# A change to a kernel

A Trainium2 kernel in raw Bass. Each change is traced through the code before it is run; then its result is given, and at the end why.

## The inputs

From the reference program:

~~~python
D_MODEL = 1024
BATCH = 1
SEQ = 1024
DEPTH = 1
PLE_DIM = 256
MIX_WIDTH = D_MODEL
POOL_WIDTH = MIX_WIDTH // 2
POOL_WINDOWS = (2, 4, 8, 16)
N_POOL_GROUPS = len(POOL_WINDOWS)
POOL_GROUP = POOL_WIDTH // N_POOL_GROUPS
HEAD_DIM = 64
ATTN_WIDTH = MIX_WIDTH - POOL_WIDTH
N_Q_HEADS = ATTN_WIDTH // HEAD_DIM
N_KV_HEADS = 2
GQA_GROUP = N_Q_HEADS // N_KV_HEADS
KV_WIDTH = N_KV_HEADS * HEAD_DIM
IN_WIDTH = POOL_WIDTH + ATTN_WIDTH + 2 * KV_WIDTH
WINDOW = 128
BLOCK = 128
D_FF = 4 * D_MODEL
LN_EPS = 1e-5
DEEPNORM_ALPHA = (2 * DEPTH) ** 0.25
DEEPNORM_BETA = (8 * DEPTH) ** -0.25
NEG_INF = -1e30
CHUNK = 64
N_PREV_CHUNKS = 8
BAND = (N_PREV_CHUNKS + 1) * CHUNK
H_A = 8
H_B = 8
W_A = H_A * HEAD_DIM
W_B = H_B * HEAD_DIM
W_MIX = W_A + W_B
W_IN = 3 * W_MIX
REL_CLIP = 128
SB_BLOCK = 128
D_FF_2 = 2816
CONV_WIDTH = 3
N_MOD = 6
EPS = 1e-6
_drawn_inputs = setup_inputs
def setup_inputs(seed=0):
    out = dict(first_inputs(seed))
    for name, value in second_inputs(seed + 1).items():
        if name != "x":
            out[name + "_2"] = value
    return out
def setup_inputs(seed=0):
    import zlib
    import numpy as np
    out = dict(_drawn_inputs(seed))
    spreads = {}
    factors = {'attn_sinks': 8.0, 'ln1_b': 2.676, 'b_ple_gate': 8.0, 'conv_b_2': 5.569}
    for name, (base, spread) in spreads.items():
        noise = np.random.default_rng([zlib.crc32(name.encode()), seed]).standard_normal(out[name].shape)
        drawn = base * np.exp(spread * noise) if base else spread * noise
        out[name] = __import__('jax').numpy.asarray(drawn.astype(out[name].dtype))
    for name, factor in factors.items():
        out[name] = (out[name] * factor).astype(out[name].dtype)
    return out
~~~

## The kernel

This version passes the check below. Parts that the changes do not touch are left out, as marked.

~~~python
import concourse.bass as bass
from concourse import mybir
from contextlib import ExitStack
F32 = mybir.dt.float32
F32R = mybir.dt.float32r
I32 = mybir.dt.int32
ALU = mybir.AluOpType
ACT = mybir.ActivationFunctionType
ds = bass.ds
P = 128
D = 1024
S = 1024
KT = D // P
RT = S // P
HB = 512
# ... lines 16 to 18 left out
QSCALE = 0.125
DFF = 4096
DFF2 = 2816
W1 = 2
WA = 5
# ... lines 24 to 38 left out
        rows, at = [], list(loads)
# ... lines 40 to 45 left out
        per = [at[0] - loads[0], at[1] - loads[1]]
# ... lines 47 to 53 left out
SEG = stream_table()
class Chain:
    def __init__(self, eng, sem):
        self.eng, self.sem, self.base, self.n, self.at = eng, sem, 0, 0, None
    def enter(self, i, per):
        self.base += self.n
        self.at, self.per, self.n = i, per, 0
    def leave(self, times):
        assert self.n == self.per, (self.n, self.per)
        self.base, self.at, self.n = self.base + times * self.per, None, 0
    def link(self, ins):
        ins.then_inc(self.sem, 1)
        self.n += 1
        if self.at is None:
            self.eng.wait_ge(self.sem, self.base + self.n)
        else:
# ... lines 70 to 77 stand in the diff
    out = out[0]
    ctx = ExitStack()
    with ctx:
        ctx.enter_context(nc.allow_non_contiguous_dma("per-feature vectors go to partitions"))
        def sem(name):
            return ctx.enter_context(nc.semaphore(name))
# ... lines 84 to 88 left out
        def place(name, shape, dt, at):
            return nc.alloc_sbuf_tensor_at(name, shape, dt, offset=at)
        KB = 1024
        R_T = region(64 * KB)
        R_A = region(32 * KB)
        R_H = region(32 * KB)
        R_M = region(32 * KB)
        R_S = region(20 * KB)
        R_W = region(10 * KB)
        R_B = region(26 * KB)
# ... lines 99 to 103 left out
        actT_hi = place("actT_hi", [P, KT, S], F32R, R_T)
        actT_lo = place("actT_lo", [P, KT, S], F32R, R_T + 32 * KB)
        acc = place("acc", [P, RT, D], F32, R_A)
        ypool = place("ypool", [P, 4, S], F32, R_A)
        o1 = place("o1", [P, RT, HB], F32, R_A + 16 * KB)
        hid_hi = place("hid_hi", [P, 4, S], F32R, R_H)
        hid_lo = place("hid_lo", [P, 4, S], F32R, R_H + 16 * KB)
        rows2 = place("rows2", [P, RT, D], F32, R_H)
# ... lines 112 to 124 stand in the diff
        evac = place("evac", [P, 2, S], F32, R_B)
        row_a = place("row_a", [P, D], F32, R_B + 8 * KB)
# ... lines 127 to 140 left out
        prob1 = place("prob1", [P, 2, 2 * P], F32, R_B + 8 * KB)
        pT1_hi = place("pT1_hi", [P, 2, 2 * P], F32R, R_B + 10 * KB)
        pT1_lo = place("pT1_lo", [P, 2, 2 * P], F32R, R_B + 12 * KB)
        NA = WA * P
        prob2 = place("prob2", [P, 2, NA], F32, R_B)
        pT2_hi = place("pT2_hi", [P, 2, NA], F32R, R_B + 5 * KB)
        pT2_lo = place("pT2_lo", [P, 2, NA], F32R, R_B + 10 * KB)
        bias2 = place("bias2", [P, 2, NA], F32, R_B + 15 * KB)
        bias_up = place("bias_up", [P, 2, NA], F32, R_B + 20 * KB)
        logit = place("logit", [P, 3, HB], F32, R_B)
# ... lines 151 to 159 left out
        ident = small("ident", [P, P])
# ... lines 161 to 192 left out
        wcnt_i = small("wcnt_i", [P, 16], I32)
# ... lines 194 to 199 stand in the diff
        w_ready = sem("w_ready")
        tile_done = sem("tile_done")
        m_rows = sem("m_rows")
        t_free = sem("t_free")
        x_used = sem("x_used")
        m_free = sem("m_free")
# ... lines 206 to 211 stand in the diff
        setup = sem("setup")
# ... lines 213 to 220 left out
        v_done = sem("v_done")
        s_done = sem("s_done")
        nm_ready = sem("nm_ready")
        p_ready = sem("p_ready")
        pt_done = sem("pt_done")
        pt_hi_s = sem("pt_hi_s")
        pt_lo_s = sem("pt_lo_s")
        pv_done = sem("pv_done")
# ... lines 229 to 238 left out
        o_done = sem("o_done")
# ... lines 240 to 262 left out
        bias_rdy = sem("bias_rdy")
        b_s = sem("b_s")
        b_l = sem("b_l")
# ... lines 266 to 273 left out
        b_pv = sem("b_pv")
# ... lines 275 to 279 left out
        TILE = {n: SEG[n]["tile"] for n in SEG}
        CH = {n: SEG[n]["chunk"] for n in SEG}
        UN = {n: SEG[n]["unit"] for n in SEG}
# ... lines 283 to 287 left out
        BSTEPS = [(hh, hf, kt) for hh in range(2) for hf in range(2) for kt in range(4 * hf + 3, -1, -1)]
        NB = len(BSTEPS)
# ... lines 290 to 295 stand in the diff
            w_in_t = w_in.rearrange("(k p) n -> p k n", p=P)
# ... lines 297 to 299 left out
            in2_t = w_in2.rearrange("(k p) n -> p k n", p=P)
            up_t = w_up.rearrange("(k p) n -> p k n", p=P)
            def raw_k(slot, a, b):
                return raw[:, slot, a * P:b * P].rearrange("p (k n) -> p k n", n=P)
# ... lines 304 to 329 left out
            with sp.Fori(0, SEG["ff"]["n"]) as i:
                for c, (u, slot, _, _) in enumerate(SEG["ff"]["rows"]):
# ... lines 332 to 334 left out
                    else:
                        sp.dma_start(raw[:, slot, 0:D], w_ff2[ds((i * 4 + (c - 4)) * P, P), :]).then_inc(raw_in[slot], 16)
            with sp.Fori(0, SEG["gate"]["n"]) as i:
                for c, (u, slot, _, _) in enumerate(SEG["gate"]["rows"]):
# ... lines 339 to 350 stand in the diff
            def up_units(name, i, i0):
                nh = sum(r_[0] == "S" for r_ in SEG[name]["rows"]) // 2
                for c, (u, slot, _, _) in enumerate(SEG[name]["rows"]):
                    room(name, None if isinstance(i, int) else i, c)
                    if u == "S":
                        col = i * (4 * P) + ((c // 2) * P + (c % 2) * DFF2 + i0 * 4 * P)
# ... lines 357 to 364 left out
        def _(pool):
# ... lines 366 to 404 left out
            def split(name, i, c):
                seg = SEG[name]
                u, slot, load, t = seg["rows"][c]
                g, size = UN[name] + c, (10 * P if name == "gate" else 8 * P)
                at = 0 if i is None else i
                def val(per, base):
                    return base if i is None else at * per + base
                pool.wait_ge(raw_in[slot], val(seg["per"][slot], load))
                if u == "M":
# ... lines 414 to 428 stand in the diff
                src = raw[:, slot, 0:size]
                nk = size // P
                pool.tensor_tensor(hi.rearrange("p (k n) -> p k n", n=P), src.rearrange("p (k n) -> p k n", n=P),
                                   ones[:, :].unsqueeze(1).to_broadcast([P, nk, P]), ALU.mult).then_inc(split_hi, 1)
# ... lines 433 to 438 stand in the diff
                else:
                    with pool.Fori(0, SEG[name]["n"]) as i:
# ... lines 441 to 443 left out
        def _(pe):
            pe.wait_ge(consts, 1)
            def passes(out_ap, a_hi, a_lo, b_hi, b_lo, start, stop, check=False):
                pe.matmul(out_ap, a_hi, b_hi, start=start, stop=False, skip_group_check=check)
                pe.matmul(out_ap, a_hi, b_lo, start=False, stop=False, skip_group_check=check)
                return pe.matmul(out_ap, a_lo, b_hi, start=False, stop=stop, skip_group_check=check)
# ... lines 450 to 466 left out
            def tile(i, per_u, u, per_t, t, rows=None):
                pe.wait_ge(w_ready, i * per_u + (u + 1))
                if not isinstance(i, int) or t + per_t * i >= 2:
                    pe.wait_ge(t_free, i * per_t + (t - 1))
                if rows is not None:
                    pe.wait_ge(m_free, i * 8 + rows)
                tile_mm(t % 2).then_inc(tile_done, 1)
# ... lines 474 to 489 left out
            def pool_mix(g):
# ... lines 491 to 494 left out
                for half in range(2):
                    last = passes(pt[:, half, :], pwr_hi[:, g, :], pwr_lo[:, g, :],
# ... lines 497 to 531 stand in the diff
                        last = passes(pt[:, hh, qt * 64:(qt + 1) * 64], pT_hi[:, s % 2, j * P:(j + 1) * P],
                                      pT_lo[:, s % 2, j * P:(j + 1) * P], v_hi[:, kt, 64 * hh:64 * hh + 64],
# ... lines 534 to 542 stand in the diff
                outputs(15)
            pe.wait_ge(tp_lo, TPJ["x"] + 16)
            for t in range(6):
                tile(0, 0, t, 0, t)
                if t == 5:
# ... lines 548 to 561 stand in the diff
                    pe.wait_ge(w_ready, u + 4 * c + 4)
                    for r in range(RT):
# ... lines 564 to 628 left out
                gate_back(i, 1)
# ... lines 630 to 640 stand in the diff
                    if hh:
                        pe.wait_ge(bias_cp, i * 4 + (2 * pp + hh))
                    for c0 in range(0, NA, HB):
                        c1 = min(c0 + HB, NA)
# ... lines 645 to 660 stand in the diff
                    hh, hf, kt = BSTEPS[s]
# ... lines 662 to 669 stand in the diff
                    _, n, co = bcols(hf, kt)
# ... lines 671 to 674 left out
                    last = pe.matmul(o, tri[:, which, :], sp_lo[:, s % 2, 0:n], start=False, stop=True,
                                     skip_group_check=True)
                    if sm is not None:
                        last.then_inc(sm, 1)
# ... lines 679 to 684 stand in the diff
                        last = passes(pt[:, hh, qt * 64:(qt + 1) * 64], wt_hi[:, s % 2, j * P:(j + 1) * P],
                                      wt_lo[:, s % 2, j * P:(j + 1) * P], v_hi[:, kt, 64 * hh:64 * hh + 64],
                                      v_lo[:, kt, 64 * hh:64 * hh + 64], s % 12 == 0 and j == 0, False, True)
                    last.then_inc(b_pv, 1)
                scores(0)
# ... lines 690 to 695 stand in the diff
                            sums_of(s - 2, 1, None)
                    if 1 <= s <= NB:
                        at(b_sp, s)
# ... lines 699 to 712 stand in the diff
            pe.wait_ge(gb_rows, 2)
# ... lines 714 to 732 left out
        def _(act):
# ... lines 734 to 769 left out
            def tile_out(i, per, t, buf, func=ACT.Copy, **kw):
                act.wait_ge(tile_done, i * per + (t + 1))
                if not isinstance(i, int) or t + per * i >= 2:
                    act.wait_ge(x_used, i * per + (t - 1))
                act.activation(buf[:, t % 2, :], pd[:, t % 2, :], func, **kw).then_inc(t_free, 1)
# ... lines 775 to 777 left out
            for t in range(5):
                tile_out(0, 0, t, evac_att)
                if t:
                    act.wait_ge(pool_mm, t)
# ... lines 782 to 788 stand in the diff
                    act.activation(prob[:, s % 2, 0:n], prob[:, s % 2, 0:n], ACT.Exp, bias=nmx[:, s:s + 1],
                                   accum_out=den[:, s:s + 1]).then_inc(p_ready, 1)
                def parts(s):
                    n = (min(s % 8, W - 1) + 1) * P
# ... lines 793 to 813 stand in the diff
            for g in range(4):
                act.activation(actT_hi[:, g, :], ypool[:, g, :], ACT.Copy).then_inc(yp_hi, 1)
# ... lines 816 to 854 left out
            def row_squares(n0):
# ... lines 856 to 858 left out
                act.wait_ge(sq_done, n0 + RT)
                act.activation(rms[:, 0:8], ssq[:, 0:8], ACT.Sqrt, bias=eps[:, 1:2], scale=1.0 / D)\
                    .then_inc(ss_done, 1)
# ... lines 862 to 890 stand in the diff
                    if s < NB:
                        n = cols(s)
# ... lines 893 to 899 stand in the diff
                        act.activation(logit[:, (s - 2) % 3, 0:n], logit[:, (s - 2) % 3, 0:n], ACT.Exp)\
                            .then_inc(b_w, 1)
                    if s < NB:
                        n = cols(s)
                        at(b_t, s + 1)
                        act.activation(soft[:, s % 2, 0:n], soft[:, s % 2, 0:n], ACT.Exp).then_inc(b_exp, 1)
# ... lines 906 to 917 stand in the diff
# ... lines 918 to 959 left out
        def _(dve):
            ch = Chain(dve, vchain)
            link = ch.link
            def split(hi, lo, src, sem_):
                link(dve.tensor_copy(hi, src))
                dve.tensor_tensor(lo, src, hi.bitcast(F32), ALU.subtract).then_inc(sem_, 1)
# ... lines 966 to 990 left out
            for g in range(4):
# ... lines 992 to 1005 left out
                dve.sem_inc(x_used, 1)
                if g:
# ... lines 1008 to 1027 stand in the diff
                    if sinks is None:
                        dve.tensor_scalar(nmx[:, s:s + 1], mx[:, s:s + 1], -1.0, None, ALU.mult)\
                            .then_inc(nm_ready, 1)
                    else:
                        h = sinks + 4 * (s // 8)
                        dve.tensor_scalar(nmx[:, s:s + 1], mx[:, s:s + 1], sink[:, h:h + 1], -1.0,
                                          ALU.max, ALU.mult).then_inc(nm_ready, 1)
# ... lines 1035 to 1047 stand in the diff
                    link(dve.tensor_tensor(den[:, :], den[:, :], sden[:, :], ALU.add))
                link(dve.reciprocal(rinv[:, :], den[:, :]))
                for hh in range(2):
                    last = dve.tensor_tensor(o_out(hh), pt[:, hh, :].rearrange("p (r c) -> p r c", c=64),
# ... lines 1052 to 1062 stand in the diff
                    .then_inc(yp_lo, 1)
# ... lines 1064 to 1162 left out
            def scaled_rows(n, rd):
                dve.wait_ge(ss_done, n)
                link(dve.reciprocal(rinv[:, 0:8], rms[:, 0:8]))
                for r in range(RT):
                    last = dve.tensor_scalar(rows2[:, r, :], acc[:, r, :], rinv[:, r:r + 1], None, ALU.mult)
# ... lines 1168 to 1196 stand in the diff
                    return n, co, kt >= 4 * hf, 2 + (hh * 2 + hf) % 2
                for s in range(NB + 2):
                    if s >= 2:
                        n, co, onto, bank = geo(s - 2)
                        lg = logit[:, (s - 2) % 3, 0:n]
                        at(b_c, s - 1)
                        ins = dve.tensor_tensor(lg, lg, pt[:, bank, co:co + n], ALU.subtract)
                        if onto:
                            link(ins)
                            ins = dve.tensor_tensor(lg[:, 0:P], lg[:, 0:P], drop[:, :], ALU.add)
# ... lines 1207 to 1221 left out
                    if s >= 2:
                        z = s - 2
# ... lines 1224 to 1240 stand in the diff
                col = 16 + n if n < 8 else 40 + n - 8
# ... lines 1242 to 1251 left out
            def gated_row(r, row_gate, gt, mf, sem_wait):
                sem_wait()
                dve.wait_ge(m_free, mf)
# ... lines 1255 to 1260 stand in the diff
                    gated_row(r, row_a, gated1, 8 * ch_ + r, lambda: dve.wait_ge(m_rows, 8 * ch_ + r + 1))
# ... lines 1262 to 1266 left out
            def up_tiles(name, i, nh):
                for j in range(nh):
                    dve.wait_ge(x_used, i * 8 + (TILE[name] + 2 * j))
                    for v in range(2):
# ... lines 1271 to 1278 left out
                        ins = dve.scalar_tensor_tensor(out=y[:, 2:S], in0=u[:, 0:S - 2], scalar=cw[:, 0, ds(f, 1)],
# ... lines 1280 to 1330 left out
~~~

## The check

Each version is built for the chip and then run in the instruction-level simulator with its race detector on. The run must end, and the outputs must be finite and agree with the reference within bounds. A version can fail by a data race, a semaphore race, a deadlock, NaN or inf, wrong values, a read of memory that it has not written, or a refusal by the build. The simulator fills memory that was never written with NaN and refuses most reads of bytes that still belong to an earlier tile.

## Change 1, to the kernel above

~~~diff
--- before.py
+++ after.py
@@ -70,8 +70,7 @@
             self.eng.wait_ge(self.sem, self.at * self.per + (self.base + self.n))
 def build(nc, x, p, w_in, w_pool, pool_scale, attn_sinks, w_out, ln1_g, ln1_b, w_ff1, w_ff2,
           ln2_g, ln2_b, w_ple, w_ple_gate, b_ple_gate, c_2, w_ada_2, b_ada_2, w_in_2, rel_rev,
-          g_a_2, g_b_2, w_out_2, w_up_2, conv_w_2, conv_b_2, w_down_2, final_g_2, out,
-          stop=99):
+          g_a_2, g_b_2, w_out_2, w_up_2, conv_w_2, conv_b_2, w_down_2, final_g_2, out):
     x, p, w_in, w_pool, w_out = x[0], p[0, 0], w_in[0], w_pool[0], w_out[0]
     w_ff1, w_ff2, w_ple, w_ple_gate = w_ff1[0], w_ff2[0], w_ple[0], w_ple_gate[0]
     w_ada, w_in2, w_out2, w_up, w_down = w_ada_2[0], w_in_2[0], w_out_2[0], w_up_2[0], w_down_2[0]
@@ -112,13 +111,16 @@
         p_rows = place("p_rows", [P, RT, 256], F32, R_H + 8 * KB)
         mv_hi = place("mv_hi", [P, 4, D], F32R, R_M)
         mv_lo = place("mv_lo", [P, 4, D], F32R, R_M + 16 * KB)
-        q_hi = place("q_hi", [P, S], F32R, R_M)
-        q_lo = place("q_lo", [P, S], F32R, R_M + 4 * KB)
-        k_hi = place("k_hi", [P, S], F32R, R_M + 8 * KB)
-        k_lo = place("k_lo", [P, S], F32R, R_M + 12 * KB)
-        v_hi = place("v_hi", [P, RT, P], F32R, R_M + 16 * KB)
-        v_lo = place("v_lo", [P, RT, P], F32R, R_M + 20 * KB)
+        def qkv_set(name, q_at, kv_at):
+            return dict(
+                q=(place(f"q_hi{name}", [P, S], F32R, q_at), place(f"q_lo{name}", [P, S], F32R, q_at + 4 * KB)),
+                k=(place(f"k_hi{name}", [P, S], F32R, kv_at), place(f"k_lo{name}", [P, S], F32R, kv_at + 4 * KB)),
+                v=(place(f"v_hi{name}", [P, RT, P], F32R, kv_at + 8 * KB),
+                   place(f"v_lo{name}", [P, RT, P], F32R, kv_at + 12 * KB)))
+        att1 = [qkv_set("1a", R_M, R_H + 8 * KB), qkv_set("1b", R_H + 24 * KB, R_H + 8 * KB)]
+        att2 = [qkv_set("2a", R_M, R_M + 8 * KB), qkv_set("2b", R_A, R_A + 8 * KB)]
         evac_att = place("evac_att", [P, 2, S], F32, R_M + 24 * KB)
+        v_cols = place("v_cols", [P, S], F32, R_A + 24 * KB)
         st_hi = place("st_hi", [P, 2, 10, P], F32R, R_S)
         st_lo = place("st_lo", [P, 2, 10, P], F32R, R_S + 10 * KB)
         raw = place("raw", [P, 2, 10 * P], F32, R_W)
@@ -194,6 +196,8 @@
         assert top[0] <= nc.sbuf_usable_end, top[0]
         pd = ctx.enter_context(nc.psum_tensor("pd", [P, 2, 2 * HB], F32))
         pt = ctx.enter_context(nc.psum_tensor("pt", [P, 4, HB], F32))
+        x_mid = nc.dram_tensor("x_mid", [S, D], F32).ap()
+        ptT = pt[:, 2:4, :].rearrange("p a b -> p (a b)")
         ext = nc.dram_tensor("rel_ext", [8, 768], F32)
         raw_in = [sem("raw_in0"), sem("raw_in1")]
         split_hi = sem("split_hi")
@@ -206,6 +210,11 @@
         tp_done = sem("tp_done")
         tp_hi = sem("tp_hi")
         tp_lo = sem("tp_lo")
+        jb_done = sem("jb_done")
+        jb_hi = sem("jb_hi")
+        jb_lo = sem("jb_lo")
+        mid_out = sem("mid_out")
+        mid_in = sem("mid_in")
         x_in = sem("x_in")
         x_back = [sem(f"x_back{r}") for r in range(RT)]
         consts = sem("consts")
@@ -290,6 +299,25 @@
         def bcols(hf, kt):
             q0 = max(kt * P, hf * HB)
             return q0, (hf + 1) * HB - q0, q0 - hf * HB
+        JOBS1 = [("Q", 0), ("Q", 1)]
+        JOBS2 = [("V", 0), ("V", 1), ("Q", 0), ("Q", 1), ("K", 0), ("K", 1), ("T", 0), ("T", 1)]
+        NJ1, NJ2, NL2 = len(JOBS1), len(JOBS2), 6
+        def job_plan(jobs, before, steps, total):
+            work = [(e, kind, half, k) for e, (kind, half) in enumerate(jobs) if kind != "T" for k in range(KT)]
+            parts = [[] for _ in range(total)]
+            rest = work[before:]
+            for g, w in enumerate(rest):
+                parts[g * steps // len(rest)].append(w)
+            for e, (kind, half) in enumerate(jobs):
+                if kind == "T":
+                    parts[total - 2 + half].append((e, kind, half, KT - 1))
+            return work[:before], parts
+        PLAN1 = job_plan(JOBS1, 0, 14, 16)
+        PLAN_A = job_plan(JOBS2, KT, 14, 16)
+        PLAN_B = job_plan(JOBS2, 0, 21, NB)
+        PLAN_ALONE = job_plan(JOBS2, 0, 14, 16)
+        def ended(part):
+            return [(e, kind, half) for e, kind, half, k in part if k == KT - 1]
         block = ctx.enter_context(nc.Block())
         @block.sync
         def _(sp):
@@ -339,12 +367,15 @@
                     room("gate", i, c)
                     sp.dma_start(raw_k(slot, 0, 8), gate_t[:, :, ds((i * 2 + c) * P, P)]).then_inc(raw_in[slot], 16)
                     sp.dma_start(raw_k(slot, 8, 10), ple_t[:, :, ds((i * 2 + c) * P, P)]).then_inc(raw_in[slot], 16)
+            sp.wait_ge(x_used, TILE["in2a"])
+            for r in range(RT):
+                sp.dma_start(x_mid[r * P:(r + 1) * P, :], acc[:, r, :]).then_inc(mid_out, 16)
             for name, base in (("in2a", 0), ("in2b", 1536)):
                 with sp.Fori(0, SEG[name]["n"]) as i:
                     for c, (u, slot, _, _) in enumerate(SEG[name]["rows"]):
                         room(name, i, c)
-                        col = i * (2 * P) + (base + (c // 3) * P + (c % 3) * 512)
-                        sp.dma_start(raw_k(slot, 0, 8), in2_t[:, :, ds(col, P)]).then_inc(raw_in[slot], 16)
+                        at = (base + (c + 2) % 3 * 512) // P + c // 3
+                        sp.dma_start(raw_k(slot, 0, 8), in2_t[:, :, ds((i * 2 + at) * P, P)]).then_inc(raw_in[slot], 16)
             for c, (u, slot, _, _) in enumerate(SEG["out2"]["rows"]):
                 room("out2", None, c)
                 sp.dma_start(raw[:, slot, 0:D], w_out2[c * P:(c + 1) * P, :]).then_inc(raw_in[slot], 16)
@@ -414,15 +445,20 @@
                     m = c - sum(r_[0] != "M" for r_ in seg["rows"])
                     j, ch = m % 4, CH[name] + m // 4
                     if name == "out" and m == 0:
-                        pool.wait_ge(pv_done, 64)
+                        pool.wait_ge(s_done, 48)
                     if name == "out2" and m == 0:
-                        pool.wait_ge(b_pv, 4 * NB)
+                        pool.wait_ge(b_pv, 3 * NB)
                     if j == 0 and ch > 0:
                         pool.wait_ge(m_rows, val(8, 8 * ch))
                     hi, lo = mv_hi[:, j, :], mv_lo[:, j, :]
                 else:
                     T = TILE[name] + t
-                    if i is not None or T >= 2:
+                    if name in ("in2a", "in2b"):
+                        w = T - TILE["in2a"] - 2
+                        pool.wait_ge(jb_done, val(2 * NJ2, 4 * NJ1 + NJ2 * (w // 3) + 2 * (w % 3) + 2))
+                    elif name == "in" and T >= 8:
+                        pool.wait_ge(jb_done, NJ1 * (T - 7))
+                    elif i is not None or T >= 2:
                         pool.wait_ge(tile_done, val(seg["tiles"], T - 1))
                     hi = st_hi[:, T % 2, 0:size // P, :].rearrange("p k n -> p (k n)")
                     lo = st_lo[:, T % 2, 0:size // P, :].rearrange("p k n -> p (k n)")
@@ -433,6 +469,8 @@
                 pool.wait_ge(split_hi, val(seg["units"], g + 1))
                 pool.tensor_tensor(lo, src, hi.bitcast(F32), ALU.subtract).then_inc(w_ready, 1)
             for name in order:
+                if name == "in2a":
+                    pool.wait_ge(tile_done, TILE["in2a"])
                 if SEG[name]["n"] == 1:
                     for c in range(SEG[name]["units"]):
                         split(name, None, c)
@@ -497,35 +535,77 @@
                                   d_hi[:, half * HB:(half + 1) * HB], d_lo[:, half * HB:(half + 1) * HB],
                                   True, True)
                 last.then_inc(pool_mm, 1)
-            def v_rows(t, n, i=0, per=0):
-                pe.wait_ge(t_free, i * 6 + (t + 1))
+            def v_rows(t):
+                pe.wait_ge(t_free, t + 1)
                 for r in range(RT):
                     last = pe.transpose(pt[:, 2 + r // 4, (r % 4) * P:(r % 4 + 1) * P],
                                         evac_att[:, t % 2, r * P:(r + 1) * P], ident[:, :])
                 last.then_inc(v_done, 1)
-            def soft_pair(W, prob, pT_hi, pT_lo, st, i=0, per=0):
+            def product(bank, slot, half, k):
+                return passes(pd[:, 0, bank * HB:(bank + 1) * HB], st_hi[:, slot, k, :], st_lo[:, slot, k, :],
+                              actT_hi[:, k, half * HB:(half + 1) * HB], actT_lo[:, k, half * HB:(half + 1) * HB],
+                              k == 0, k == KT - 1)
+            def jobs1(j, part):
+                for e, _, half, k in part:
+                    if k == 0:
+                        if half == 0:
+                            pe.wait_ge(w_ready, 7 + j)
+                        if j:
+                            pe.wait_ge(jb_lo, NJ1 * j + e - 1)
+                    last = product(half, j % 2, half, k)
+                    if k == KT - 1:
+                        last.then_inc(jb_done, 1)
+            def jobs2(i, q, part):
+                for e, kind, half, k in part:
+                    if k == 0 or kind == "T":
+                        if kind != "T" and half == 0:
+                            pe.wait_ge(w_ready, i * 6 + (UN["in2a"] + 3 * q + e // 2 + 1))
+                        if e in (2, 3):
+                            pe.wait_ge(jb_hi, i * (2 * NJ2) + (4 * NJ1 + NJ2 * q + e - 1))
+                        elif e < 2:
+                            pe.wait_ge(jb_lo, i * (2 * NL2) + (4 * NJ1 + NL2 * q + e - 1))
+                        else:
+                            pe.wait_ge(jb_lo, i * (2 * NL2) + (4 * NJ1 + NL2 * q + e - 3))
+                    if kind == "T":
+                        for r in range(4):
+                            last = pe.transpose(pd[:, 0, half * HB + r * P:half * HB + (r + 1) * P],
+                                                v_cols[:, (4 * half + r) * P:(4 * half + r + 1) * P], ident[:, :])
+                    else:
+                        last = product(half, (3 * q + e // 2) % 2, half, k)
+                    if k == KT - 1:
+                        last.then_inc(jb_done, 1)
+            def soft_pair(W, prob, pT_hi, pT_lo, kv, st, i, per, pair, qk_ready, v_ready, before, beside):
+                (q_hi, q_lo), (k_hi, k_lo), (v_hi, v_lo) = kv["q"], kv["k"], kv["v"]
                 def scores(s):
                     hh, qt = s // 8, s % 8
                     n = min(qt, W - 1) + 1
                     k0 = (qt - n + 1) * P
-                    if s >= 2:
-                        pe.wait_ge(pt_lo_s, i * per + (st + s - 1))
+                    if s >= 1:
+                        pe.wait_ge(nm_ready, i * per + (st + s))
+                    else:
+                        qk_ready()
                     b = slice(64 * hh, 64 * hh + 64)
                     for c0 in range(0, n * P, HB):
                         c1 = min(c0 + HB, n * P)
-                        last = passes(pd[:, s % 2, c0:c1], q_hi[b, qt * P:(qt + 1) * P],
+                        last = passes(pd[:, 1, c0:c1], q_hi[b, qt * P:(qt + 1) * P],
                                       q_lo[b, qt * P:(qt + 1) * P], k_hi[b, k0 + c0:k0 + c1],
                                       k_lo[b, k0 + c0:k0 + c1], True, True)
                     last.then_inc(s_done, 1)
                 def turn(s):
                     pe.wait_ge(p_ready, i * per + (st + s + 1))
+                    if s >= 1:
+                        pe.wait_ge(pt_lo_s, i * per + (st + s))
                     for j in range(min(s % 8, W - 1) + 1):
-                        last = pe.transpose(pd[:, s % 2, j * P:(j + 1) * P],
+                        last = pe.transpose(ptT[:, j * P:(j + 1) * P],
                                             prob[:, s % 2, j * P:(j + 1) * P], ident[:, :])
                     last.then_inc(pt_done, 1)
                 def outputs(s):
                     hh, qt = s // 8, s % 8
                     n = min(qt, W - 1) + 1
+                    if s == 0:
+                        v_ready()
+                        if st or pair:
+                            pe.wait_ge(o_done, i * 2 + pair)
                     pe.wait_ge(pt_lo_s, i * per + (st + s + 1))
                     for j in range(n):
                         kt = qt - n + 1 + j
@@ -534,9 +614,11 @@
                                       v_lo[:, kt, 64 * hh:64 * hh + 64], j == 0, j == n - 1)
                     last.then_inc(pv_done, 1)
                 scores(0)
+                before()
                 for s in range(16):
                     if s + 1 < 16:
                         scores(s + 1)
+                    beside(s)
                     turn(s)
                     if s:
                         outputs(s - 1)
@@ -548,14 +630,19 @@
                     pool_mix(3)
                 elif 1 <= t <= 3:
                     pool_mix(t - 1)
-            v_rows(5, 0)
+            v_rows(5)
+            pe.wait_ge(t_free, 6)
+            for part in PLAN1[1]:
+                jobs1(0, part)
+            def nothing(s=0):
+                pass
             for j in range(4):
-                if j:
-                    pe.wait_ge(x_used, 6 + j)
-                tile(0, 0, 6 + j, 0, 6 + j)
-                pe.wait_ge(x_used, 7 + j)
-                soft_pair(W1, prob1, pT1_hi, pT1_lo, 16 * j)
+                soft_pair(W1, prob1, pT1_hi, pT1_lo, att1[j % 2], 16 * j, 0, 0, j,
+                          lambda: pe.wait_ge(jb_lo, NJ1 * j + 2),
+                          lambda: pe.wait_ge(x_used, 6),
+                          nothing, lambda s: jobs1(j + 1, PLAN1[1][s]) if j < 3 else None)
             pe.wait_ge(o_done, 4)
+            pe.sem_inc(tile_done, 4)
             transposes("o1", o1, range(4))
             def out_chunks(ch, u, hi, lo, name, tiles):
                 for c in range(2):
@@ -630,11 +717,6 @@
             pe.wait_ge(row_rd, 1)
             transposes("m1", rows2, range(8))
             pe.wait_ge(tp_lo, TPJ["m1"] + 16)
-            def proj(name, i, pp):
-                for c in range(3):
-                    tile(i, 6, UN[name] + 3 * pp + c, 6, TILE[name] + 3 * pp + c)
-                v_rows(TILE[name] + 3 * pp + 2, 0, i)
-                pe.wait_ge(x_used, i * 6 + (TILE[name] + 3 * pp + 3))
             def bias_flip(i, pp):
                 pe.wait_ge(bias_in, i * 32 + (16 * pp + 16))
                 for hh in range(2):
@@ -645,16 +727,23 @@
                         last = pe.matmul(pt[:, 2 + c0 // HB, 0:c1 - c0], flip[:, :], bias_up[:, hh, c0:c1],
                                          start=True, stop=True)
                     last.then_inc(bias_mm, 1)
+            pe.wait_ge(t_free, TILE["in2a"])
+            for part in PLAN_ALONE[1]:
+                jobs2(0, 0, part)
+            def a_ready(i, pp, n):
+                pe.wait_ge(jb_lo, i * (2 * NL2) + (4 * NJ1 + NL2 * pp + n))
             with pe.Fori(0, 2) as i:
                 for pp in range(2):
-                    proj("in2a", i, pp)
-                    bias_flip(i, pp)
-                    pe.wait_ge(bias_rdy, i * 4 + (2 * pp + 2))
-                    soft_pair(WA, prob2, pT2_hi, pT2_lo, 64 + 16 * pp, i, 32)
-            def stick_pair(i, pp):
-                st, per = NB * pp, 2 * NB
+                    def before():
+                        jobs2(i, pp + 1, PLAN_A[0])
+                        bias_flip(i, pp)
+                    soft_pair(WA, prob2, pT2_hi, pT2_lo, att2[pp], 64 + 16 * pp, i, 32, 4 + pp,
+                              lambda: a_ready(i, pp, 4), lambda: a_ready(i, pp, 6),
+                              before, lambda s: jobs2(i, pp + 1, PLAN_A[1][s]))
+            def stick_pair(pair, kv):
+                (q_hi, q_lo), (k_hi, k_lo), (v_hi, v_lo) = kv["q"], kv["k"], kv["v"]
                 def at(sem_, n):
-                    pe.wait_ge(sem_, i * per + (st + n))
+                    pe.wait_ge(sem_, NB * pair + n)
                 def seg(s):
                     return BSTEPS[s][0] * 2 + BSTEPS[s][1]
                 def scores(s):
@@ -662,8 +751,10 @@
                     q0, n, _ = bcols(hf, kt)
                     if s >= 2:
                         at(b_l, s - 1)
+                    elif s == 0:
+                        pe.wait_ge(jb_lo, 4 * NJ1 + NL2 * (4 + pair) + 4)
                     b = slice(64 * hh, 64 * hh + 64)
-                    passes(pd[:, s % 2, 0:n], k_hi[b, kt * P:(kt + 1) * P], k_lo[b, kt * P:(kt + 1) * P],
+                    passes(pd[:, 1, (s % 2) * HB:(s % 2) * HB + n], k_hi[b, kt * P:(kt + 1) * P], k_lo[b, kt * P:(kt + 1) * P],
                            q_hi[b, q0:q0 + n], q_lo[b, q0:q0 + n], True, True).then_inc(b_s, 1)
                 def sums_of(s, which, sm):
                     hh, hf, kt = BSTEPS[s]
@@ -679,6 +770,9 @@
                 def outputs(s):
                     hh, hf, kt = BSTEPS[s]
                     q0, n, _ = bcols(hf, kt)
+                    if s == 0:
+                        pe.wait_ge(jb_lo, 4 * NJ1 + NL2 * (5 + pair))
+                        pe.wait_ge(o_done, 8 + pair)
                     at(b_ws, s + 1)
                     for j in range(n // P):
                         qt = q0 // P + j
@@ -690,6 +784,8 @@
                 for s in range(NB + 2):
                     if s + 1 < NB:
                         scores(s + 1)
+                    if s < NB and pair < 3:
+                        jobs2(0, 5 + pair, PLAN_B[1][s])
                     if 2 <= s:
                         at(b_sub, s - 1)
                         if s - 1 < NB and seg(s - 1) == seg(s - 2):
@@ -699,14 +795,13 @@
                         sums_of(s - 1, 0, b_c)
                     if 2 <= s:
                         outputs(s - 2)
-            with pe.Fori(0, 2) as i:
-                for pp in range(2):
-                    proj("in2b", i, pp)
-                    stick_pair(i, pp)
+            for pair in range(4):
+                stick_pair(pair, att2[pair % 2])
             for n in range(16):
                 pe.wait_ge(diag_rdy, n + 1)
                 if n == 0:
                     pe.wait_ge(o_done, 12)
+                    pe.sem_inc(tile_done, 24)
                 pe.matmul(pt[:, n // 4, (n % 4) * P:(n % 4 + 1) * P], ones[:, :], diag[:, :],
                           start=True, stop=True).then_inc(bc_mm, 1)
             pe.wait_ge(row_rd, 2)
@@ -782,7 +877,21 @@
                     act.activation(ypool[:, t - 1, :], pt[:, 0:2, :].rearrange("p a b -> p (a b)"), ACT.Copy,
                                    scale=pscale[:, t - 1:t]).then_inc(pool_out, 1)
             tile_out(0, 0, 5, evac_att)
-            def soft_pair(prob, pT_hi, W, st, sinks, i=0, per=0):
+            def job_hi(i, n, kv, ends):
+                for e, kind, half in ends:
+                    act.wait_ge(jb_done, i * (2 * NJ2) + (n + e + 1))
+                    src = pd[:, 0, half * HB:(half + 1) * HB]
+                    cols = slice(half * HB, (half + 1) * HB)
+                    if kind == "V":
+                        act.activation(v_cols[:, cols], src, ACT.Copy).then_inc(jb_hi, 1)
+                    elif kind == "T":
+                        act.activation(kv["v"][0][:, 4 * half:4 * half + 4, :].rearrange("p a b -> p (a b)"),
+                                       src, ACT.Copy).then_inc(jb_hi, 1)
+                    elif kind == "Q":
+                        act.activation(kv["q"][0][:, cols], src, ACT.Copy, scale=QSCALE).then_inc(jb_hi, 1)
+                    else:
+                        act.activation(kv["k"][0][:, cols], src, ACT.Copy).then_inc(jb_hi, 1)
+            def soft_pair(prob, pT_hi, W, st, sinks, i, per, jobs):
                 def exps(s):
                     n = (min(s % 8, W - 1) + 1) * P
                     act.wait_ge(nm_ready, i * per + (st + s + 1))
@@ -793,21 +902,28 @@
                     act.wait_ge(pt_done, i * per + (st + s + 1))
                     if s >= 2:
                         act.wait_ge(pv_done, i * per + (st + s - 1))
-                    act.activation(pT_hi[:, s % 2, 0:n], pd[:, s % 2, 0:n], ACT.Copy).then_inc(pt_hi_s, 1)
+                    act.activation(pT_hi[:, s % 2, 0:n], ptT[:, 0:n], ACT.Copy).then_inc(pt_hi_s, 1)
                 for s in range(16):
                     exps(s)
                     if s:
                         parts(s - 1)
+                        jobs(s - 1)
                 parts(15)
+                jobs(15)
                 if sinks is not None:
                     for hh in range(2):
                         h = sinks + 4 * hh
                         act.activation(sden[:, 8 * hh:8 * hh + 8], nmx[:, 8 * hh:8 * hh + 8], ACT.Exp,
                                        bias=sink[:, h:h + 1]).then_inc(sink_e, 1)
+            for part in PLAN1[1]:
+                job_hi(0, 0, att1[0], ended(part))
             for j in range(4):
-                tile_out(0, 0, 6 + j, evac_att, scale=QSCALE)
-                soft_pair(prob1, pT1_hi, W1, 16 * j, j)
+                if j:
+                    act.wait_ge(o_done, j)
+                soft_pair(prob1, pT1_hi, W1, 16 * j, j, 0, 0,
+                          lambda s: job_hi(0, NJ1 * (j + 1), att1[(j + 1) % 2], ended(PLAN1[1][s])) if j < 3 else None)
             act.wait_ge(o_done, 4)
+            act.sem_inc(t_free, 4)
             act.dma_start(row_a[:, :], spread(ln1_g, 0, D)).then_inc(gb_in, 16)
             act.dma_start(row_b[:, :], spread(ln1_b, 0, D)).then_inc(gb_in, 16)
             act.wait_ge(tile_done, 10)
@@ -862,29 +978,29 @@
             act.wait_ge(x_used, TILE["in2a"])
             row_squares(0)
             tp_scaled("m1", lambda k: modT[:, 8 + k:9 + k], lambda k: modT[:, k:k + 1])
-            def proj_out(name, i, pp):
-                t = TILE[name] + 3 * pp
-                tile_out(i, 6, t, evac_att, scale=QSCALE)
-                tile_out(i, 6, t + 1, evac_att)
-                tile_out(i, 6, t + 2, evac_att)
             rel_ap = rel_rev
             act.dma_start(ext.ap()[:, 511:767], rel_ap[:, 0:256]).then_inc(ext_in, 16)
             act.dma_start(ext.ap()[:, 0:511].unsqueeze(2), bass.AP(rel_rev.tensor, 0, [[257, 8], [0, 511], [1, 1]])).then_inc(ext_in, 16)
             act.wait_ge(ext_in, 32)
+            act.wait_ge(mid_out, 16 * RT)
+            for part in PLAN_ALONE[1]:
+                job_hi(0, 4 * NJ1, att2[0], ended(part))
             with act.Fori(0, 2) as i:
                 for pp in range(2):
+                    def jobs(part):
+                        job_hi(i, 4 * NJ1 + NJ2 * (pp + 1), att2[(pp + 1) % 2], ended(part))
+                    act.wait_ge(o_done, i * 2 + (4 + pp))
                     act.dma_start(bias_up[:, :, :], bass.AP(ext, i * (4 * 768) + 2 * pp * 768,
                                                             [[1, P], [768, 2], [1, NA]])).then_inc(bias_in, 16)
-                    proj_out("in2a", i, pp)
+                    jobs(PLAN_A[0])
                     for hh in range(2):
                         act.wait_ge(bias_mm, i * 4 + (2 * pp + hh + 1))
                         act.activation(bias2[:, hh, :], pt[:, 2:4, :].rearrange("p a b -> p (a b)")[:, 0:NA],
                                        ACT.Copy).then_inc(bias_cp, 1)
-                    soft_pair(prob2, pT2_hi, WA, 64 + 16 * pp, None, i, 32)
-            def stick_pair(i, pp):
-                st, per = NB * pp, 2 * NB
+                    soft_pair(prob2, pT2_hi, WA, 64 + 16 * pp, None, i, 32, lambda s: jobs(PLAN_A[1][s]))
+            def stick_pair(pair):
                 def at(sem_, n):
-                    act.wait_ge(sem_, i * per + (st + n))
+                    act.wait_ge(sem_, NB * pair + n)
                 def cols(s):
                     return bcols(*BSTEPS[s][1:])[1]
                 for s in range(NB + 2):
@@ -893,7 +1009,8 @@
                         at(b_s, s + 1)
                         if s >= 3:
                             at(b_ws, s - 2)
-                        act.activation(logit[:, s % 3, 0:n], pd[:, s % 2, 0:n], ACT.Copy).then_inc(b_l, 1)
+                        act.activation(logit[:, s % 3, 0:n], pd[:, 1, (s % 2) * HB:(s % 2) * HB + n], ACT.Copy)\
+                            .then_inc(b_l, 1)
                     if s >= 2:
                         at(b_sub, s - 1)
                         n = cols(s - 2)
@@ -906,12 +1023,15 @@
                         at(b_exp, s + 1)
                         act.activation(soft[:, s % 2, 0:n], soft[:, s % 2, 0:n], ACT.Ln, bias=1.0)\
                             .then_inc(b_ln, 1)
+                    if 1 <= s <= NB and pair < 3:
+                        job_hi(0, 4 * NJ1 + NJ2 * (5 + pair), att2[(pair + 1) % 2], ended(PLAN_B[1][s - 1]))
             act.preload_act_table_set("natural_log_exp_and_others")
-            with act.Fori(0, 2) as i:
-                for pp in range(2):
-                    proj_out("in2b", i, pp)
-                    stick_pair(i, pp)
+            for pair in range(4):
+                act.wait_ge(o_done, 8 + pair)
+                stick_pair(pair)
             act.wait_ge(o_done, 12)
+            act.sem_inc(t_free, 24)
+            act.dma_start(acc[:, :, :], x_mid.rearrange("(r p) n -> p r n", p=P)).then_inc(mid_in, 16)
             for n in range(16):
                 r, h = n // 2, n % 2
                 if n >= 2:
@@ -1008,20 +1128,35 @@
                     dve.wait_ge(pool_mm, g)
                 split(d_hi[:, :], d_lo[:, :], src, d_ready)
             dve.wait_ge(t_free, 5)
-            split(k_hi[:, :], k_lo[:, :], evac_att[:, 0, :], x_used)
-            def v_split(i, n, per):
-                dve.wait_ge(v_done, i * per + n)
-                split(v_hi[:, :, :].rearrange("p a b -> p (a b)"), v_lo[:, :, :].rearrange("p a b -> p (a b)"),
-                      pt[:, 2:4, :].rearrange("p a b -> p (a b)"), x_used)
-            v_split(0, 1, 0)
-            def soft_pair(prob, pT_hi, pT_lo, W, bias_ap, st, sinks, o_out, i=0, per=0):
+            split(att1[0]["k"][0][:, :], att1[0]["k"][1][:, :], evac_att[:, 0, :], x_used)
+            dve.wait_ge(v_done, 1)
+            split(att1[0]["v"][0][:, :, :].rearrange("p a b -> p (a b)"),
+                  att1[0]["v"][1][:, :, :].rearrange("p a b -> p (a b)"), ptT[:, :], x_used)
+            def job_lo(i, n, kv, ends):
+                for e, kind, half in ends:
+                    if kind == "V":
+                        continue
+                    dve.wait_ge(jb_hi, i * (2 * NJ2) + (n + e + 1))
+                    src = pd[:, 0, half * HB:(half + 1) * HB]
+                    cols = slice(half * HB, (half + 1) * HB)
+                    if kind == "Q":
+                        hi, lo = kv["q"]
+                        dve.scalar_tensor_tensor(out=lo[:, cols], in0=src, scalar=QSCALE, in1=hi[:, cols].bitcast(F32),
+                                                 op0=ALU.mult, op1=ALU.subtract).then_inc(jb_lo, 1)
+                    elif kind == "K":
+                        hi, lo = kv["k"]
+                        dve.tensor_tensor(lo[:, cols], src, hi[:, cols].bitcast(F32), ALU.subtract).then_inc(jb_lo, 1)
+                    else:
+                        hi, lo = (t_[:, 4 * half:4 * half + 4, :].rearrange("p a b -> p (a b)") for t_ in kv["v"])
+                        dve.tensor_tensor(lo, src, hi.bitcast(F32), ALU.subtract).then_inc(jb_lo, 1)
+            def soft_pair(prob, pT_hi, pT_lo, W, bias_ap, st, sinks, o_out, i, per, jobs):
                 def top(s):
                     n = (min(s % 8, W - 1) + 1) * P
                     dve.wait_ge(s_done, i * per + (st + s + 1))
                     if s >= 2:
                         dve.wait_ge(pt_done, i * per + (st + s - 1))
                     dve.memset(nmx[:, s:s + 1], 0.0)
-                    link(dve.tensor_tensor_reduce(out=prob[:, s % 2, 0:n], in0=pd[:, s % 2, :][:, 0:n],
+                    link(dve.tensor_tensor_reduce(out=prob[:, s % 2, 0:n], in0=pd[:, 1, 0:n],
                                                   in1=bias_ap(s // 8)[:, W * P - n:W * P], scale=1.0,
                                                   scalar=-3e38, op0=ALU.add, op1=ALU.max,
                                                   accum_out=mx[:, s:s + 1]))
@@ -1035,13 +1170,15 @@
                 def low(s):
                     n = (min(s % 8, W - 1) + 1) * P
                     dve.wait_ge(pt_hi_s, i * per + (st + s + 1))
-                    dve.tensor_tensor(pT_lo[:, s % 2, 0:n], pd[:, s % 2, 0:n], pT_hi[:, s % 2, 0:n].bitcast(F32),
+                    dve.tensor_tensor(pT_lo[:, s % 2, 0:n], ptT[:, 0:n], pT_hi[:, s % 2, 0:n].bitcast(F32),
                                       ALU.subtract).then_inc(pt_lo_s, 1)
                 for s in range(16):
                     top(s)
                     if s:
                         low(s - 1)
+                        jobs(s - 1)
                 low(15)
+                jobs(15)
                 dve.wait_ge(pv_done, i * per + (st + 16))
                 if sinks is not None:
                     dve.wait_ge(sink_e, 2 * (sinks + 1))
@@ -1052,11 +1189,14 @@
                                              rinv[:, 8 * hh:8 * hh + 8].unsqueeze(2).to_broadcast([P, 8, 64]),
                                              ALU.mult)
                 last.then_inc(o_done, 1)
+            for part in PLAN1[1]:
+                job_lo(0, 0, att1[0], ended(part))
             for j in range(4):
-                dve.wait_ge(t_free, 7 + j)
-                split(q_hi[:, :], q_lo[:, :], evac_att[:, j % 2, :], x_used)
                 soft_pair(prob1, pT1_hi, pT1_lo, W1, lambda hh: bias1[:, j + 4 * hh, :], 16 * j, j,
-                          lambda hh: o1[:, :, (j + 4 * hh) * 64:(j + 4 * hh + 1) * 64])
+                          lambda hh: o1[:, :, (j + 4 * hh) * 64:(j + 4 * hh + 1) * 64], 0, 0,
+                          lambda s: job_lo(0, NJ1 * (j + 1), att1[(j + 1) % 2], ended(PLAN1[1][s]))
+                          if j < 3 else None)
+            dve.sem_inc(x_used, 4)
             for g in range(4):
                 dve.wait_ge(yp_hi, g + 1)
                 dve.tensor_tensor(actT_lo[:, g, :], ypool[:, g, :], actT_hi[:, g, :].bitcast(F32), ALU.subtract)\
@@ -1168,29 +1308,25 @@
                 last.then_inc(row_rd, 1)
             scaled_rows(1, 1)
             tp_lo_scaled("m1")
-            def proj_split(name, i, pp, nv):
-                t = TILE[name] + 3 * pp
-                for n, (hi, lo) in enumerate(((q_hi, q_lo), (k_hi, k_lo))):
-                    dve.wait_ge(t_free, i * 6 + (t + n + 1))
-                    split(hi[:, :], lo[:, :], evac_att[:, (t + n) % 2, :], x_used)
-                v_split(i, nv + pp, 2)
             def rows_of(i, col):
                 return rows2[:, :, ds(i * 256 + col, 64)]
+            for part in PLAN_ALONE[1]:
+                job_lo(0, 4 * NJ1, att2[0], ended(part))
             with dve.Fori(0, 2) as i:
-                ch.enter(i, 2 * (3 + 16 + 1))
+                ch.enter(i, 2 * (16 + 1))
                 for pp in range(2):
-                    proj_split("in2a", i, pp, 2)
                     dve.wait_ge(bias_cp, i * 4 + (2 * pp + 2))
                     dve.memset(bias2[0:64, :, 576:640], -BIG).then_inc(bias_rdy, 1)
                     dve.memset(bias2[64:128, :, 0:64], -BIG).then_inc(bias_rdy, 1)
                     dve.wait_ge(bias_rdy, i * 4 + (2 * pp + 2))
                     soft_pair(prob2, pT2_hi, pT2_lo, WA, lambda hh: bias2[:, hh, :], 64 + 16 * pp, None,
-                              lambda hh: rows_of(i, (2 * pp + hh) * 64), i, 32)
+                              lambda hh: rows_of(i, (2 * pp + hh) * 64), i, 32,
+                              lambda s: job_lo(i, 4 * NJ1 + NJ2 * (pp + 1), att2[(pp + 1) % 2],
+                                               ended(PLAN_A[1][s])))
             ch.leave(2)
-            def stick_pair(i, pp):
-                st, per = NB * pp, 2 * NB
+            def stick_pair(pair):
                 def at(sem_, n):
-                    dve.wait_ge(sem_, i * per + (st + n))
+                    dve.wait_ge(sem_, NB * pair + n)
                 def geo(s):
                     hh, hf, kt = BSTEPS[s]
                     _, n, co = bcols(hf, kt)
@@ -1224,17 +1360,16 @@
                         n = geo(z)[0]
                         at(b_w, z + 1)
                         split(wt_hi[:, z % 2, 0:n], wt_lo[:, z % 2, 0:n], logit[:, z % 3, 0:n], b_ws)
+                    if 1 <= s <= NB and pair < 3:
+                        job_lo(0, 4 * NJ1 + NJ2 * (5 + pair), att2[(pair + 1) % 2], ended(PLAN_B[1][s - 1]))
                 at(b_pv, NB)
                 for hh in range(2):
-                    last = dve.tensor_copy(rows_of(i, HB + (2 * pp + hh) * 64),
+                    last = dve.tensor_copy(rows_of(0, HB + (2 * pair + hh) * 64),
                                            pt[:, hh, :].rearrange("p (r c) -> p r c", c=64))
                 last.then_inc(o_done, 1)
-            with dve.Fori(0, 2) as i:
-                ch.enter(i, 2 * (3 + 24 * 3 + 16 * 2))
-                for pp in range(2):
-                    proj_split("in2b", i, pp, 6)
-                    stick_pair(i, pp)
-            ch.leave(2)
+            for pair in range(4):
+                stick_pair(pair)
+            dve.sem_inc(x_used, 24)
             for n in range(16):
                 if n:
                     dve.wait_ge(bc_mm, n)
@@ -1255,6 +1390,7 @@
                 link(dve.tensor_tensor(gt[:, :], pdr(r), row_gate[:, :], ALU.mult))
                 dve.tensor_tensor(acc[:, r, :], acc[:, r, :], gt[:, :], ALU.add).then_inc(m_free, 1)
             dve.wait_ge(gb_rows, 2)
+            dve.wait_ge(mid_in, 16)
             for c in range(2):
                 for r in range(RT):
                     ch_ = CH["out2"] + c
~~~

### Trace

1. Hunks in order:
 - The `stop` argument goes.
 - Q/K/V become sets: att1 (q at R_M or R_H+24K, k/v shared at R_H+8K) and att2 (R_M, or R_A 0–24K), plus `v_cols` at R_A+24K.
 - `x_mid` in DRAM, the view `ptT` (pt banks 2,3), and semaphores jb_done, jb_hi, jb_lo, mid_out, mid_in are new.
 - `job_plan` makes lists of projection work.
 - SP spills acc and loads in2 units as V, Q, K.
 - Pool gets new slot waits.
 - PE runs projections in pd[:,0] beside attention, with scores in pd[:,1] and transposes in ptT.
 - ACT and DVE get job_hi and job_lo.
 - Stick pairs are unrolled, and tile_done, t_free and x_used are made up by 4 and 24.

2. Weight order. `(base + (c + 2) % 3 * 512) // P + c // 3`: c=0 gives base+1024 (V), c=1 base (Q), c=2 base+512 (K); c=3..5 repeat one block on. PE waits w_ready at `UN["in2a"] + 3*q + e//2 + 1`, and e//2 is 0 V, 1 Q, 2 K. With q=pp+1 and i*6, the last in2a trip reaches q=4, the first in2b unit. These match.

3. Plans. PLAN1: 16 items, g*14//16, ends in parts 6 and 13. PLAN_A: V0 first, then 40 items; V1 ends in part 2, Q0 5, Q1 8, K0 10, K1 13, T in 14 and 15. PLAN_B: NB = 2*(4+8) = 24, 48 items over 21 parts, T in 22 and 23.

4. Reuse of pd[:,0] banks. Job e reuses the bank of e-2. For e=2,3 the reader is only ACT's V copy: jb_hi ≥ base+e-1, that is 1 and 2. For e=4..7 jb_lo ≥ e-3: 1, 2, 3, 4 are Q0, Q1, K0, K1. For e=0, jb_lo ≥ NL2*q-1 above base is the earlier T0; e=1 is T1. Before q=0, `pe.wait_ge(t_free, TILE["in2a"])` frees the last gate tile. T needs v_cols; PE already waited for both V copies at e=2,3.

5. Stationary slots. Pool writing tile T waits for tile T-2: w=0 gives 8+2 (V0,V1), w=1 gives 8+4, w=2 gives 8+6, w=3 gives 16+2. For in2b t=0, w=10 gives 8+24+4, Q of pair 3. For w=-2 and -1 the limits are 4 and 6, already met, and `pool.wait_ge(tile_done, TILE["in2a"])` guards. Stage one: T=8 waits jb_done 2, T=9 waits 4. `(3 * q + e // 2) % 2` needs TILE["in2a"] even; the table is not printed, though Pool's static `T % 2` inside loops needs an even tile count in each looped trip, and "in" has ten.

6. Can stage one read K before it is split? qk_ready waits only jb_lo 2. The K and V splits precede job_lo on DVE, a strict FIFO by the Trainium skill's TensorE page; the kernel also signals a run of DVE writes by its last one. In job_lo the writer of jb_lo follows the V split, which itself waits on a later link. V is waited on directly by x_used 6. Odd pairs read K/V through the "1b" names, while only "1a" is written; both names place the same bytes with the same shapes, so those bytes are written.

7. Scores in one buffer. scores(s), s≥1, waits nm_ready s, after DVE's only read of pd[:,1]. Scores(0) of a later pair follows turn(15), which waited p_ready 16. W=5 uses 640 columns, banks 2 and 3 only.

8. ptT. turn(s) waits pt_lo_s s, so low(s-1) has read it, after ACT's read by pt_hi_s. turn(0) in the first pair: does the V split still read ptT? p_ready comes from top(0), behind that split on DVE. In stage two bias_flip writes ptT; DVE waits bias_cp 2pp+2 before top(0), so turn(0) comes after ACT's copies. PE's lost bias_rdy wait is not needed: scores do not touch bias2, and DVE waits it before the add.

9. Overwriting bias_up, bias2, den and pT: ACT waits o_done 4+pp+2i (j in stage one), so the earlier pair's readers are done. DVE itself ends on pv_done. pt banks 0 and 1: outputs(0) waits o_done pair; the stick pair waits 8+pair.

10. Cycle? In PLAN_A, PE at part 5 (Q1) waits ACT's jobs(2), which needs scores(3) and turn(2), already issued. T1 at part 15 waits K1 from part 13; ACT needs scores(14), turn(13), again earlier. PLAN_B: e=2 starts in part 7 and needs part 3, handled in ACT's trip 4; T1 in 23 needs part 20. No trip waits for a later one.

11. Space shared with weights. `s_done` 48 ends pair 2's scores, the last use of q 1a at R_M; pair 3's q is in R_H, and stage one's k/v do not lie in R_M. `b_pv` 3*NB ends pair 2, the last on att2[0]; pair 3 has no jobs. att2 sets alternate, and ACT/DVE write the other set only after jb_done, behind PE's former reads. Whether x_back or p loads enter R_H during stage one is in left-out lines.

12. acc spill. SP waits x_used TILE["in2a"], the same wait ACT uses before reading acc. ACT waits mid_out 128, all eight stores, before v_cols. DVE's reads of acc precede the m1 transposes, hence the jobs. The reload waits o_done 12; rows (r p) match on both sides; DVE waits mid_in 16. This obeys the completion rule of the Trainium skill's DMA page.

13. Counts. tile_done and t_free stood at 6 and x_used at 6; +4 gives 10, and +24 covers eight pairs of three. Each sem_inc follows full waits or has readers behind o_done: a sequencer increment cannot overtake anything relied on. Chain: 16 links plus reciprocal, twice, is 34 = `2 * (16 + 1)`. Stick links outside a loop use base+n.

14. Operands. The new scalar_tensor_tensor has one PSUM input and one SBUF input; Pool touches no PSUM; job groups stay one per bank with start at k=0. Q's hi and lo both carry QSCALE. rows_of(0, HB+(2*pair+hh)*64) equals the old column.

15. Weighing: no fault is found. The riskiest access is att2[1]/v_cols over acc, closed by `act.wait_ge(mid_out, 16 * RT)` and `dve.wait_ge(mid_in, 16)`; what remains is an unseen R_H user in stage one and the aliased K/V names. The forecast is a pass.

Verdict before the run: it passes the check (chance of passing: 77 in 100).

### Result

The version read memory that it had not written, or went out of bounds.

~~~text
RuntimeError: Attempt to read data for sbuf tensor k_hi1b_68 (id: 25) accessed memory that's potentially conflicting with
  - k_hi1a_62 (line 89, 
~~~

## Trying a fix

The message names the tensor read, `k_hi1b`, and the conflicting one, `k_hi1a`; the rest is cut. The change builds `att1` with two calls that share `kv_at` = `R_H + 8 * KB`, so K and V get second tensors over the same bytes. Only `att1[0]["k"]` and `att1[0]["v"]` are ever split, and `job_lo` and `job_hi` write nothing but Q in stage one. Pair 1 takes `att1[j % 2]` and its `scores(0)` reads `k_hi1b`, whose bytes still belong to `k_hi1a`. Step 6 of the trace saw both names and wrongly let them pass: equal shape and place do not pass ownership on. `k_lo1b`, `v_hi1b` and `v_lo1b` have the same slip. The repair must make both sets hold the same K/V handles while Q keeps its two places. The definition is the place, since it mends all four names; `att2` writes both its sets.

~~~diff
--- before.py
+++ after.py
@@ -118,5 +118,7 @@
                 v=(place(f"v_hi{name}", [P, RT, P], F32R, kv_at + 8 * KB),
                    place(f"v_lo{name}", [P, RT, P], F32R, kv_at + 12 * KB)))
-        att1 = [qkv_set("1a", R_M, R_H + 8 * KB), qkv_set("1b", R_H + 24 * KB, R_H + 8 * KB)]
+        att1 = [qkv_set("1a", R_M, R_H + 8 * KB)]
+        att1.append(dict(att1[0], q=(place("q_hi1b", [P, S], F32R, R_H + 24 * KB),
+                                     place("q_lo1b", [P, S], F32R, R_H + 28 * KB))))
         att2 = [qkv_set("2a", R_M, R_M + 8 * KB), qkv_set("2b", R_A, R_A + 8 * KB)]
         evac_att = place("evac_att", [P, 2, S], F32, R_M + 24 * KB)
~~~

Odd pairs now read the tensors that the K and V splits wrote, so the refusal at `k_hi1b` goes, and the other three aliases go with it. Addresses, space totals and semaphore counts stay as they were. The risk is what the early stop hid: a use of R_H during stage one in left-out lines, such as `p_rows`, and all of the stage-two interleaving, which has not run yet. The printed waits hold when recounted, so a pass is more likely than not. Chance of passing: 72 in 100.

The patched version passed the check.

The pass bears out the cause, and that the waits printed in the change satisfy the check. The patch only quiets the check: addresses, shapes, instructions and order stay the same, since just the K/V handles of the second set change. It gives up no overlap and no part of the change. `att2` needs no such mend, as both its sets are filled under their own names. The patched version was not run on a chip.

## Why change 1 failed

The deciding rule is stated with the check: the simulator "refuses most reads of bytes that still belong to an earlier tile". Before the change one set of Q/K/V tensors served every pair, so each was read under the name it was written by. A chip would probably read the right values: both names have equal offsets, shape and dtype, and the waits lie on the engines and not on names (not run).

The trace in hindsight. Step 6 took the address as what counts, although the rule for ownership is printed with the check. Asking who writes the second set's K and V under their own names gives nobody. Step 15 listed "the aliased K/V names" as a leftover and still forecast a pass.

Step 6's cover for the K split was not the fault: the patched version keeps the same waits and passed. The K copy is waited on by its own `link`. The K subtraction rests on `jb_lo` 2, whose increments are on later instructions on DVE, because `x_used` 6 is waited on only in `outputs(0)`, after `scores(0)` has read K. The counts in steps 3, 4, 5 and 13 hold against the printed lines.

To carry over. When a change places a second set of named tensors over bytes that a first set fills, check that each tensor object read is also the one written; equal address and shape do not satisfy a checker that tracks ownership by tensor.
